# A change to a kernel

A Trainium2 kernel in Tile. Each change is traced through the code before it is run; then its result is given, and at the end why.

## The inputs

From the reference program:

~~~python
D_MODEL = 1024
BATCH = 1
SEQ = 1024
DEPTH = 1
DEC_BATCH = 8
DEC_SEQ = 8
PAST_LEN = 8192
PAGE_SIZE = 128
D_FF = 2816
POOL_WINDOWS = (2, 4, 8, 16)
N_POOL_GROUPS = 4
POOL_WIDTH = D_MODEL
POOL_GROUP = POOL_WIDTH // N_POOL_GROUPS
POOL_HIST = 16 - 1
SSD_EXPAND = 2
D_INNER = SSD_EXPAND * D_MODEL
SSD_HEAD_DIM = 64
N_SSD_HEADS = D_INNER // SSD_HEAD_DIM
N_SSD_GROUPS = 4
HEADS_PER_GROUP = N_SSD_HEADS // N_SSD_GROUPS
D_STATE = 128
CONV_WIDTH = 4
BC_DIM = N_SSD_GROUPS * D_STATE
CONV_DIM = D_INNER + 2 * BC_DIM
CHUNK = 128
N_BRANCHES = 2
IN_PROJ_DIM = POOL_WIDTH + D_INNER + CONV_DIM + N_SSD_HEADS + N_BRANCHES * D_MODEL
EPS = 1e-6
kernel_name = 'hybrid_pool_ssd_macaron_step'
~~~

The reference program's inputs, by name, type and shape:

~~~text
x_prompt: float32 [1, 1024, 1024]
x_sample: float32 [8, 8, 1024]
state_pool: float32 [1, 8, 15, 1024]
state_conv: float32 [1, 8, 3, 3072]
state_ssm: float32 [1, 8, 32, 64, 128]
norm_ffn1: float32 [1, 1024]
ffn1_w_in: float32 [1, 1024, 5632]
ffn1_w_out: float32 [1, 2816, 1024]
norm_mix: float32 [1, 1024]
w_in: float32 [1, 1024, 8224]
pool_w_group: float32 [1, 4, 256, 256]
pool_scale: float32 [1, 1024]
pool_w_out: float32 [1, 1024, 1024]
conv_w: float32 [1, 4, 3072]
conv_b: float32 [1, 3072]
dt_bias: float32 [1, 32]
a_log: float32 [1, 32]
d_skip: float32 [1, 32]
ssd_norm: float32 [1, 2048]
ssd_w_out: float32 [1, 2048, 1024]
w_o: float32 [1, 1024, 1024]
norm_ffn2: float32 [1, 1024]
ffn2_w_in: float32 [1, 1024, 5632]
ffn2_w_out: float32 [1, 2816, 1024]
norm_final: float32 [1024]
~~~

## The kernel

This version passes the check below. Parts that the changes do not touch are left out, as marked.

~~~python
from contextlib import ExitStack
import concourse.bass as bass
import concourse.tile as tile
from concourse import mybir
from concourse.masks import make_identity
from concourse._compat import with_exitstack
F32 = mybir.dt.float32
F32R = mybir.dt.float32r
I32 = mybir.dt.int32
AF = mybir.ActivationFunctionType
ALU = mybir.AluOpType
P = 128
D = 1024
KD = D // P
FF = 2816
NFF = FF // P
SEQ = 1024
NB, NT = 8, 8
NS = NB * NT
EPS = 1e-6
HIST = 15
CH = 128
NH, NG, HPG, HD, DS = 32, 4, 8, 64, 128
CONVD = 3072
OFF_U, OFF_Z, OFF_X, OFF_B, OFF_C = 0, 1024, 3072, 5120, 5632
OFF_DT, OFF_G0, OFF_G1 = 6144, 6176, 7200
HALVES = (0, 1)
NTOK = (512, 576)
PIECES = (((0, 512),), ((0, 288), (288, 576)), ((0, 256),), ((256, 576),))
HALF_OF = (0, 1, 1, 1)
NPAIR = (256, 288)
N_ACT, N_PAIR, N_BIG, N_PD = 42, 8, 3, 4
N_RAW, N_W = 6, 3
N_FX, N_S, N_PDF = 17, 4, 6
N_PLAIN, N_APART = (3, 2), 1
N_GATE = (6, 4)
PRODUCTS = (("1", 0), ("2", 1), ("6", 0), ("5", 2), ("7", 0), ("3", 2), ("4", 0))
N_FP = 4
STEP = (5.0, 3.8)
STEP_S = 1.0
POST, RIPE = 1.0, 3.0
GP = (1.5, 1.2)
HN_AT, HN_PACE = 25.0, 2.0
MP = 2.0
R_WAIT0 = 3.5
R_WAIT = 0.5
F_Y = 0.5
X1_AT = 4.0
T_AT, T_PACE = 2.0, 1.5
TURN_AT, CONST_AT = 60.0, 40.0
HP, HP_ST, HP_EV, HP_SC = 40, 0, 60, 80
SETS = (((0,), (1,), (2,), (3,)), ((0, 1), (2,), (3,)))
PART_AT, PART_W, PART_PACE = 20.0, 4.0, 3.0
@with_exitstack
def tile_hybrid_pool_ssd_macaron(
    ctx: ExitStack,
    tc: tile.TileContext,
    x_prompt, x_sample, state_pool, state_conv, state_ssm,
    norm_ffn1, ffn1_w_in, ffn1_w_out, norm_mix, w_in, pool_w_group, pool_scale, pool_w_out,
    conv_w, conv_b, dt_bias, a_log, d_skip, ssd_norm, ssd_w_out, w_o,
    norm_ffn2, ffn2_w_in, ffn2_w_out, norm_final,
    c_tri, c_strict, c_tri_s, c_strict_s, c_bsel, c_invcnt,
    y_prompt, y_sample, new_pool_p, new_conv_p, new_ssm_p, new_pool_s, new_conv_s, new_ssm_s,
):
    nc = tc.nc
    V, S, T, G = nc.vector, nc.scalar, nc.tensor, nc.gpsimd
    dma = nc.sync.dma_start
    cp = ctx.enter_context(tc.tile_pool(name="const", bufs=1))
    sp = ctx.enter_context(tc.tile_pool(name="work", bufs=2))
    dp = ctx.enter_context(tc.tile_pool(name="dram", bufs=1, space=bass.MemoryType.DRAM))
    uid = [0]
    def nm(s):
        uid[0] += 1
        return f"{s}_{uid[0]}"
    def act(shape=(P, 576), dt=F32, name="a"):
        return sp.tile(list(shape), dt, tag="act", bufs=N_ACT, name=nm(name))
    def pair(n, name="hl"):
        t = sp.tile([P, 2, 576], F32R, tag="pair", bufs=N_PAIR, name=nm(name))
        return t[:, 0, :n], t[:, 1, :n], t
    stage = {}
    def open_stage(name, npd):
        st = ExitStack()
        stage["p"] = st.enter_context(tc.tile_pool(name=name, bufs=2))
        stage["ps"] = st.enter_context(tc.tile_pool(name=name + "_psum", bufs=8, space=bass.MemoryType.PSUM))
        stage["npd"], stage["name"] = npd, name
        return st
    def big(dt=F32, name="b"):
        return stage["p"].tile([P, 4, 576], dt, tag="big", bufs=N_BIG, name=nm(name))
    def small(shape, name="s", bufs=2, dt=F32, pool=None):
        return (pool or stage["p"]).tile(list(shape), dt, tag=name, bufs=bufs, name=nm(name))
    def fx(dt=F32, name="x"):
        if stage["name"] == "mix":
            return act((P, 576), dt, name)
        return stage["p"].tile([P, 592], dt, tag="fx", bufs=N_FX, name=nm(name))
    def psum(tag="ps", name="ps"):
        npd = stage["npd"]
        return stage["ps"].tile([P, 512], F32, tag=tag, bufs=npd if tag == "pd" else 8 - npd, name=nm(name))
# ... lines 98 to 100 left out
        def __init__(self, gen, delay):
            self.gen, self.due, self.done = gen, pe[0] + delay, False
        def step(self):
            try:
                self.due = pe[0] + (next(self.gen) or 0.0)
            except StopIteration:
                self.done = True
                chains.remove(self)
    def start(gen, delay=0.0):
        c = Chain(gen, delay)
        chains.append(c)
        return c
    def later(delay, fn):
        def g():
            fn()
            return
            yield
        return start(g(), delay)
    def hold_back(d):
        for c in chains:
            c.due += d
    def finish(c):
        while not c.done:
            c.step()
    def tick():
        while chains:
            c = min(chains, key=lambda q: q.due)
            if c.due > pe[0]:
                return
            c.step()
    def mm(out, lhsT, rhs, start=True, stop=True, free=False):
        T.matmul(out, lhsT, rhs, start=start, stop=stop, skip_group_check=free)
        pe[0] += max(out.free_size(), 64) / 2400.0 * (1 if rhs.dtype == F32R else 4)
    def tr(out, in_, idn):
        T.transpose(out, in_, idn)
        pe[0] += 0.107
    def const(shape, src, name):
        t = cp.tile(list(shape), F32, tag=name, name=name)
        nc.scalar.dma_start(t, src)
        return t
    ident = cp.tile([P, P], F32, tag="ident", name="ident")
    make_identity(nc, ident)
    ones = cp.tile([P, P], F32, tag="ones", name="ones")
    G.memset(ones, 1.0)
    mhalf = cp.tile([P, 8], F32, tag="mhalf", name="mhalf")
    G.memset(mhalf, -0.5)
    rows = []
    def row_vec(src1d, n):
        rows.append((src1d, n))
        return sum(r[1] for r in rows[:-1])
# ... lines 151 to 161 left out
    cols = cp.tile([P, nr], F32, tag="cols", name="cols")
    def load_cols(lo_, hi_):
        rt = act((P, P), name="rows")
        at = 0
        for src, n in rows:
            if lo_ <= at < hi_:
                (dma if lo_ else nc.scalar.dma_start)(rt[at - lo_ : at - lo_ + n, :], src.rearrange("(k p) -> k p", p=P))
            at += n
        yield 8
        pt = psum("ps", "prow")
        tr(pt[:, : hi_ - lo_], rt[: hi_ - lo_, :], ident[: hi_ - lo_, : hi_ - lo_])
        V.tensor_copy(cols[:, lo_:hi_], pt[:, : hi_ - lo_])
    tri = cp.tile([P, P], F32, tag="tri", name="tri")
    strict = cp.tile([P, P], F32, tag="strict", name="strict")
    tri_s = cp.tile([NS, NS], F32, tag="tri_s", name="tri_s")
    strict_s = cp.tile([NS, NS], F32, tag="strict_s", name="strict_s")
    bsel = cp.tile([NS, NB], F32, tag="bsel", name="bsel")
    bsel3 = cp.tile([96, 4], F32, tag="bsel3", name="bsel3")
    invcnt = cp.tile([P, 16], F32, tag="invcnt", name="invcnt")
    dtb = cp.tile([NH, 1], F32, tag="dtb", name="dtb")
    Abc = cp.tile([P, NH], F32, tag="Abc", name="Abc")
    Dcol = cp.tile([P, 16], F32, tag="Dcol", name="Dcol")
    hp = [0]
    late = []
    def load_consts():
        yield from load_cols(nr0, nr1)
        yield from load_cols(nr1, nr)
        for t, src in ((tri, c_tri), (strict, c_strict), (tri_s, c_tri_s), (strict_s, c_strict_s), (bsel, c_bsel),
                       (invcnt, c_invcnt.partition_broadcast(P)), (dtb, dt_bias[0].rearrange("(h o) -> h o", o=1)),
                       (Abc, a_log[0].partition_broadcast(P))):
            hold(t, late[1][:1, 0, :1])
            dma(t, src)
        dsk = d_skip[0].rearrange("(q h) -> h q", h=2)
        for hh in range(2):
            hold(Dcol[hh * HD :], late[1][hh * HD : hh * HD + 1, 0, :1])
            dma(Dcol[hh * HD : (hh + 1) * HD, :], dsk[hh].partition_broadcast(HD))
        for i in range(3):
            hold(bsel3[i * 32 :], late[1][i * 32 : i * 32 + 1, 0, :1])
            dma(bsel3[i * 32 : (i + 1) * 32, :], c_bsel[0:32, 0:4])
        yield 12
        S.activation(Abc, Abc, AF.Exp)
        V.tensor_scalar_mul(Abc, Abc, -1.0)
    xspill = [[dp.tile([P, NTOK[h]], F32, tag=f"xs{h}_{m}", name=f"xspill{h}_{m}") for m in range(KD)] for h in HALVES]
    accd = [[dp.tile([P, NTOK[h]], F32, tag=f"ac{h}_{m}", name=f"accd{h}_{m}") for m in range(KD)] for h in HALVES]
    acs_d = [dp.tile([4, NH, CH], F32, tag=f"acsd{h}", name=f"acsd{h}") for h in HALVES]
    acs_sd = dp.tile([NH, NS], F32, tag="acssd", name="acssd")
    cd_sd = dp.tile([NH, NB], F32, tag="cdsd", name="cdsd")
    dtd_sd = dp.tile([NS, NH], F32, tag="dtdsd", name="dtdsd")
    def spill(name, n):
        return [[dp.tile([P, NTOK[h]], F32, tag=f"{name}{h}_{k}", name=f"{name}{h}_{k}") for k in range(n)] for h in HALVES]
    convd, zd, gd, dhd, dld = (spill(*a) for a in (("cv", 24), ("zd", 16), ("gd", 16), ("dh", KD), ("dl", KD)))
    xnd = [dp.tile([P, NTOK[0]], F32, tag=f"xn{k}", name=f"xnd{k}") for k in range(KD)]
    dtp = [dp.tile([P, 576], F32, tag=f"dtp{h}", name=f"dtp{h}") for h in HALVES]
    ahead = {}
    def hold(t, src):
        G.tensor_copy(t[:1, :1], src)
    def load_w(w, k0, nk, c0, ncol=P, behind=None, keep=False):
        if (k0, c0) in ahead:
            return ahead.pop((k0, c0))
        if (w.tensor.name, k0, c0) in parted:
            nth[0] += 1
            out = []
            for t, src in zip(("wh", "wl"), parted[w.tensor.name, k0, c0]):
                if nth[0] % 2:
                    o = sp.tile([P, 4 * P], F32, tag="wraw", bufs=N_RAW, name=nm(t)).bitcast(F32R)
                else:
                    o = sp.tile([P, 4 * P], F32R, tag=t, bufs=N_W, name=nm(t))
                o = o[:, : nk * P]
                dma(o.bitcast(F32), src)
                out.append(o.rearrange("p (k c) -> p k c", c=ncol))
            return tuple(out)
        raw, wh, wl = (sp.tile([P, 4 * P], d, tag=t, bufs=n, name=nm(t))[:, : nk * ncol]
                       for t, d, n in (("wraw", F32, N_RAW), ("wh", F32R, N_W), ("wl", F32R, N_W)))
        if behind is not None:
            hold(raw, behind)
        dma(raw.rearrange("p (k c) -> p k c", c=ncol),
            w[k0 * P : (k0 + nk) * P, c0 : c0 + ncol].rearrange("(k p) c -> p k c", p=P))
        with tc.high_priority(hp[0]):
            S.activation(wh, raw, AF.Copy)
            V.tensor_tensor(wl, raw, wh.bitcast(F32), op=ALU.subtract)
        if keep:
            to = [dp.tile([P, nk * P], F32, tag=nm("part"), name=nm("part")) for _ in range(2)]
            for a, b in zip(to, (wh, wl)):
                dma(a, b.bitcast(F32))
            parted[w.tensor.name, k0, c0] = to
        return wh.rearrange("p (k c) -> p k c", c=ncol), wl.rearrange("p (k c) -> p k c", c=ncol)
    parted, nth = {}, [0]
    def part(w, chunks, wait=PART_W, pace=PART_PACE):
        for k0, nk, c0 in chunks:
            t = fx(name="pr")[:, : nk * P]
            dma(t.rearrange("p (k c) -> p k c", c=P),
                w[k0 * P : (k0 + nk) * P, c0 : c0 + P].rearrange("(k p) c -> p k c", p=P))
            yield wait
            a = fx(F32R, "ph")[:, : nk * P]
            split(t, a, t.bitcast(F32R))
            to = [dp.tile([P, nk * P], F32, tag=nm("part"), name=nm("part")) for _ in range(2)]
            dma(to[0], a.bitcast(F32))
            dma(to[1], t)
            parted[w.tensor.name, k0, c0] = to
            yield pace
    def products(out, Wh, Wl, kk, cs, xs, k, nk):
        for ps_, (W, lo_) in enumerate(((Wh, False), (Wh, True), (Wl, False))):
            for (h, fh, fl), pts in zip(xs, out):
                X = (fl if lo_ else fh)[k]
                for pt, (a, b) in zip(pts, PIECES[h]):
                    mm(pt[:, : b - a], W[:, kk, cs], X[:, a:b],
                       start=(k == 0 and ps_ == 0), stop=(k == nk - 1 and ps_ == 2))
    def banks(xs, tag, name):
        return [[psum(tag, name) for _ in PIECES[x[0]]] for x in xs]
    def dense(w, rk0, nk, c0, xs, tag="pd", name="pd", keep=False):
        out = banks(xs, tag, name)
        for kb in range(0, nk, 4):
            n4 = min(4, nk - kb)
            wh, wl = load_w(w, rk0 + kb, n4, c0, keep=keep and xs[0][0] == 0)
            for kk in range(n4):
                products(out, wh, wl, kk, slice(0, P), xs, kb + kk, nk)
                tick()
        return out
    def dense2(w, rk0, c0, xs, tags=("pd", "pd"), name="pd"):
        wh, wl = load_w(w, rk0, 2, c0, 2 * P)
        for j in range(2):
            out = banks(xs, tags[j], name)
            for k in range(2):
                products(out, wh, wl, k, slice(j * P, (j + 1) * P), xs, k, 2)
            yield out
            tick()
    def split(src, hi, lo, scale=1.0):
        S.activation(hi, src, AF.Identity, scale=scale)
        if isinstance(scale, float) and scale == 1.0:
            V.tensor_tensor(lo, src, hi.bitcast(F32), op=ALU.subtract)
        else:
            V.scalar_tensor_tensor(lo, src, scale, hi.bitcast(F32), op0=ALU.mult, op1=ALU.subtract)
    def rsqrt(r, ss):
        G.tensor_tensor(r, ss, mhalf[: ss.shape[0], : ss.shape[1]], op=ALU.pow)
    def along(out, r, i, n=P):
        tr(out, r[:n, i : i + 1].broadcast_to([n, P]), ident[:n, :n])
    def rstd(tiles, h, count, out, pace=1.0):
        N = NTOK[h]
# ... lines 300 to 311 left out
        pt = psum("ps", "pss")
# ... lines 313 to 334 left out
        yield 1.5
    def scaled(out, pts, h, r):
        for pt, (a, b) in zip(pts, PIECES[h]):
            V.tensor_tensor(out[:, a:b], pt[:, : b - a], r[:, a:b], op=ALU.mult)
    def func(out, pts, h, f, scale=1.0):
        for pt, (a, b) in zip(pts, PIECES[h]):
            S.activation(out[:, a:b], pt[:, : b - a], f, scale=scale)
    def wino_weights(w, ka, kb, nk, ca, cb, raws=None):
        if raws is None:
            raws = wino_raw(w, ka, kb, nk, ca, cb)
        a11, a12, a21, a22 = raws
        def add(a, b, op, name):
            t = stage["p"].tile([P, 4 * P], F32, tag="wsum", bufs=N_S, name=nm(name))[:, : nk * P]
            with tc.high_priority(hp[0]):
                G.tensor_tensor(t, a, b, op=op)
            return t
        def parts(a):
            wh, wl = (sp.tile([P, 4 * P], F32R, tag=t, bufs=N_W, name=nm(t))[:, : nk * P] for t in ("wh", "wl"))
            with tc.high_priority(hp[0]):
                S.activation(wh, a, AF.Copy)
                V.tensor_tensor(wl, a, wh.bitcast(F32), op=ALU.subtract)
            return wh.rearrange("p (k c) -> p k c", c=P), wl.rearrange("p (k c) -> p k c", c=P)
        yield parts(a11)
        yield parts(a12)
        s1 = add(a21, a22, ALU.add, "s1")
        s2 = add(s1, a11, ALU.subtract, "s2")
        yield parts(s2)
        yield parts(s1)
        s3 = add(a11, a21, ALU.subtract, "s3")
        yield parts(s3)
        s4 = add(a12, s2, ALU.subtract, "s4")
        yield parts(s4)
        yield parts(a22)
    def wino_raw(w, ka, kb, nk, ca, cb):
        out = []
        for k0, c0 in ((ka, ca), (kb, ca), (ka, cb), (kb, cb)):
            raw = sp.tile([P, 4 * P], F32, tag="wraw", bufs=N_RAW, name=nm("wraw"))[:, : nk * P]
            dma(raw.rearrange("p (k c) -> p k c", c=P), w[k0 * P : (k0 + nk) * P, c0 : c0 + P].rearrange("(k p) c -> p k c", p=P))
            out.append(raw)
        return out
    def wino(weights, nk, xs, after, beside=True):
        banks = [[None] * 3 for _ in xs]
        for (p, b), (wh, wl) in zip(PRODUCTS, weights):
            for i, (h, X) in enumerate(xs):
                n = NPAIR[h]
                new = banks[i][b] is None
                if new:
                    banks[i][b] = psum("pd", "pw" + p)
                out = banks[i][b][:, :n]
                if h == 0 and beside:
                    both = banks[i][b].rearrange("p (a b) -> p a b", a=2)
                    for k in range(nk):
                        x = X[p][k]
                        mm(both, wh[:, k, :], x, start=new and k == 0, stop=False, free=True)
                        mm(out, wl[:, k, :], x[:, 0, :], start=False, stop=k == nk - 1, free=True)
                    after(p, i, banks[i])
                    tick()
                    continue
                for k in range(nk):
                    xh, xl = X[p][k] if h else (X[p][k][:, 0, :], X[p][k][:, 1, :])
                    for j, (W, x) in enumerate(((wh, xh), (wh, xl), (wl, xh))):
                        mm(out, W[:, k, :], x, start=new and k == 0 and j == 0, stop=k == nk - 1 and j == 2, free=True)
                after(p, i, banks[i])
                tick()
    def combine(h, xn, hi, lo, hl, X, pace):
        n = NPAIR[h]
        f, s_ = slice(0, n), slice(n, 2 * n)
# ... lines 402 to 405 left out
        def sub(out, a, b):
            G.tensor_tensor(out, a, b, op=ALU.subtract)
        def put(src, p, a=None, b=None):
            both = None
            if a is None:
                t = act((P, 576), F32R, "X")
                a, b = t[:, f], t[:, s_]
                both = t[:, : 2 * n].rearrange("p (a b) -> p a b", a=2)
            S.activation(a, src, AF.Copy)
            V.tensor_tensor(b, src, a.bitcast(F32), op=ALU.subtract)
            X[p].append((a, b) if h else both)
# ... lines 417 to 434 left out
    def ffn_in(wi, ff, xs):
        out = {}
        def after0(p, i, bk):
            A, B, C = bk
            n = NPAIR[0]
            f, s_ = slice(0, n), slice(n, 2 * n)
            if p == "1":
                out[i] = o = {"g": fx(name="g"), "t": fx(name="t"), "v": fx(name="v")}
                S.copy(o["t"][:, : 2 * n], A)
                return
            g, t, v = out[i]["g"], out[i]["t"], out[i]["v"]
            def halves(o, x):
                G.tensor_tensor(o, x[:, f], x[:, s_], op=ALU.add)
            if p == "2":
                V.tensor_tensor(g[:, : 2 * n], B, t[:, : 2 * n], op=ALU.add)
                halves(g[:, f], g)
                if len(xs) > 1:
                    S.activation(g[:, f], g[:, f], AF.Silu)
            elif p == "6":
                S.copy(v[:, : 2 * n], A)
                if len(xs) == 1:
                    tc.keep_in_program_order(S.activation(g[:, f], g[:, f], AF.Silu))
            elif p == "5":
                S.copy(t[:, : 2 * n], C)
            elif p == "7":
                V.tensor_tensor(t[:, : 2 * n], A, t[:, : 2 * n], op=ALU.add)
                halves(t[:, f], t)
            elif p == "3":
                V.tensor_tensor(v[:, : 2 * n], C, v[:, : 2 * n], op=ALU.add)
                halves(g[:, s_], v)
                S.activation(g[:, s_], g[:, s_], AF.Silu)
            else:
                S.copy(t[:, s_], A[:, s_])
                V.tensor_tensor(t[:, s_], A[:, f], t[:, s_], op=ALU.add)
                V.tensor_tensor(g[:, f], g[:, f], t[:, s_], op=ALU.mult)
                G.tensor_tensor(g[:, s_], g[:, s_], t[:, f], op=ALU.mult)
                dma(hdram[0][ff], g[:, : 2 * n])
        def after(p, i, bk):
            h = xs[i][0]
            if h == 0:
                return after0(p, i, bk)
            n = NPAIR[h]
            A, B, C = (b[:, :n] if b is not None else None for b in bk)
            if p == "1":
                t = fx(name="t")
                out[i] = o = {"g": fx(name="g"), "t1": t[:, :n], "t5": t[:, :n], "t2": t[:, n : 2 * n]}
                S.copy(o["t1"], A)
                return
            o = out[i]
            g1, g2 = o["g"][:, :n], o["g"][:, n : 2 * n]
            if p == "2":
                V.tensor_tensor(g1, B, o["t1"], op=ALU.add)
                S.activation(g1, g1, AF.Silu)
            elif p == "6":
                S.copy(o["t2"], A)
            elif p == "5":
                S.copy(o["t5"], C)
            elif p == "7":
                V.tensor_tensor(o["t5"], A, o["t5"], op=ALU.add)
            elif p == "3":
                V.tensor_tensor(g2, C, o["t2"], op=ALU.add)
                S.activation(g2, g2, AF.Silu)
            else:
                V.tensor_tensor(g1, g1, A, op=ALU.mult)
                G.tensor_tensor(g2, g2, o["t5"], op=ALU.mult)
                dma(hdram[h][ff], o["g"][:, : 2 * n])
        wino(wino_weights(wi, 0, 4, 4, ff * P, FF + ff * P), 4, xs, after)
    def ffn_in_plain(wi, ff, x):
        h = x[0]
        g = fx(name="g")
        pg, pu = banks([x], "pd", "pg")[0], banks([x], "pd", "pu")[0]
        for kb in (0, 4):
            ws = [load_w(wi, kb, 4, c0 + ff * P) for c0 in (0, FF)]
            for kk in range(4):
                for pts, (wh, wl) in zip((pg, pu), ws):
                    products([pts], wh, wl, kk, slice(0, P), [x], kb + kk, KD)
                    tick()
        func(g, pg, h, AF.Silu)
        for pt, (a, b) in zip(pu, PIECES[h]):
            V.tensor_tensor(g[:, a:b], g[:, a:b], pt[:, : b - a], op=ALU.mult)
        dma(hdram[h][ff], g[:, : NTOK[h]])
    def operands(prep, plain):
        X, behind = [{}, {}], []
        for h in HALVES:
            finish(prep[h][0])
            x = prep[h][1][0]
            gen = combine(h, x[3], x[1], x[2], x[4], X[h], T_PACE)
            def first(gen):
                for p in gen:
                    if p is None:
                        return
                    yield p
            c = start(first(gen), T_AT)
            plain(x[:3])
            behind.append(start(rest(c, gen)))
        for c in behind:
            finish(c)
        return X
    def ffn(wi, wo, prep, after, half=None, side=None):
        def plain(x):
            for ff in range(N_PLAIN[x[0]]):
                ffn_in_plain(wi, ff, x)
        X = operands(prep, plain)
        if side:
            side = start(side, PART_AT)
        for ff in range(N_PLAIN[1], N_PLAIN[0]):
            ffn_in(wi, ff, [(1, X[1])])
        for ff in range(N_PLAIN[0], NFF - N_APART):
            ffn_in(wi, ff, [(h, X[h]) for h in HALVES])
        for h in HALVES:
            for ff in range(NFF - N_APART, NFF):
                ffn_in(wi, ff, [(h, X[h])])
        if side:
            finish(side)
        for h in HALVES:
            N = NTOK[h]
            parts = [], []
            for k in range(NFF):
                own = k < 4 if h == 0 else not half and k >= NFF - 2
                if 4 <= k < 4 + N_PAIR and (h == 0 or half):
                    a, t, _ = pair(576, "hp")
                    t = t.bitcast(F32)
                else:
                    t, a = (fx(d, n_) if own else act((P, 576), d, n_) for d, n_ in ((F32, "hr"), (F32R, "hh")))
                t = t[:, :N]
                dma(t, hdram[h][k])
                split(t, a[:, :N], t.bitcast(F32R))
                parts[0].append(a)
                parts[1].append(t.bitcast(F32R))
            xt = []
            for ms in ((0, 1),) + tuple((m,) for m in range(2, KD)):
                po = [banks([(h,)], "pd", "po")[0] for _ in ms]
                for kb in range(0, NFF, 4):
                    n4 = min(4, NFF - kb)
                    for m, pts in zip(ms, po):
                        wh, wl = load_w(wo, kb, n4, m * P)
                        for kk in range(n4):
                            products([pts], wh, wl, kk, slice(0, P), [(h, *parts)], kb + kk, NFF)
                            tick()
                for m, pts in zip(ms, po):
                    x_ = fx(name="x")
                    dma(x_[:, :N], xspill[h][m])
                    for pt, (a, b) in zip(pts, PIECES[h]):
                        V.scalar_tensor_tensor(x_[:, a:b], pt[:, : b - a], 0.5, x_[:, a:b], op0=ALU.mult, op1=ALU.add)
                    xt.append(x_)
                if half and ms[-1] == KD // 2 - 1:
                    half(h, xt)
            after(h, xt)
    def rest(c, gen):
        finish(c)
        yield from gen
    hdram = [[dp.tile([P, NTOK[h]], F32, tag=f"hd{h}_{k}", name=f"hd{h}_{k}") for k in range(NFF)] for h in HALVES]
    def blocks_of(h):
        bl = [(x_prompt[0, (4 * h + i) * P : (4 * h + i + 1) * P, :], i * P, P) for i in range(4)]
        if h == 1:
            bl.append((x_sample.rearrange("b t d -> (b t) d"), 512, NS))
        return bl
    def load_x(h, out):
        N = NTOK[h]
        blocks = blocks_of(h)
        nb = len(blocks)
        ss = small((P, 4, 5), "xss", 2)
        if h == 1:
            G.memset(ss, 1.0)
        raws = []
        for src, _, c in blocks:
            raws.append([])
            for q in range(2):
                t = act((P, 512), name="xin")
                if h == 1:
                    hold(t, late[0][:1, 0, :1])
                dma(t[:c, :], src[:, q * 512 : (q + 1) * 512])
                raws[-1].append(t)
        late.append(ss)
        yield X1_AT if h else 0.2
        for i, (_, c0, c) in enumerate(blocks):
            for q in range(2):
                junk = act((P, 512), name="junk")
                S.activation(junk[:c], raws[i][q][:c], AF.Square, accum_out=ss[:c, q, i : i + 1])
            yield 0.5
        v = ss[:, 0, :nb]
# ... lines 616 to 621 left out
        for i, (_, c0, c) in enumerate(blocks):
# ... lines 623 to 660 left out
    def norm_parts(xt, h, gi, out, pace=1.0, away=None):
        N = NTOK[h]
# ... lines 663 to 679 left out
    prep1m = [None, None]
    def after1(h, xt):
        o = []
        if h == 0:
# ... lines 684 to 694 left out
    def mix_dt(h, xs):
        N = NTOK[h]
        nch = 4 + h
        n = nch * NH
        pd = dense(W, 0, KD, OFF_DT, xs, name="pdt")[0]
        dfm = fx(name="dfm")[:NH, :N]
        for pt, (a, b) in zip(pd, PIECES[h]):
# ... lines 702 to 766 left out
    uhist = cp.tile([P, KD, HIST], F32, tag="uhist", name="uhist")
    chist = cp.tile([P, 24, 3], F32, tag="chist", name="chist")
    W = w_in[0]
    BASE = {"c": OFF_X, "u": OFF_U, "z": OFF_Z, "g": OFF_G0}
    BEFORE = {"c": 3, "u": HIST, "z": 0, "g": 0}
    work, hists, poster, hurry = [], {}, [None], [False]
    def post(gen):
        work.append((pe[0] + RIPE, gen))
    def post_gate(h, i, x):
        S.activation(x, x, AF.Tanh, scale=0.5)
        dma(gd[h][i], x)
        yield POST
    def post_z(h, i, x):
        S.activation(x, x, AF.Silu)
        dma(zd[h][i], x)
        yield POST
    def post_conv(h, ct, raw, new):
        N = NTOK[h]
        t = fx(name="ct")
        parts = [(t[:, :512], lambda j: raw[:, j : j + 512])]
# ... lines 787 to 805 left out
    def post_u(h, k, raw, smp):
        N = NTOK[h]
# ... lines 808 to 851 left out
    def done(kind, i, h, raw):
        H, N = BEFORE[kind], NTOK[h]
# ... lines 854 to 878 left out
    def ct0(i):
        return 16 + i % 4 if i >= 16 else i // 2
# ... lines 881 to 904 left out
    def proj_pair(kind, ia, ib, xs):
        H, c0 = BEFORE[kind], BASE[kind]
# ... lines 907 to 914 left out
            def turn():
                for q, i in enumerate((ia, ib)):
                    smp = fx(name="urs")[:, :552].rearrange("p (q b r) -> p q b r", q=3, b=NB)
                    smp = [smp[:, q_] for q_ in range(3)]
                    pt = psum("ps", "puh")
                    tr(pt[:, :120], t[:120, q * P : (q + 1) * P], ident[:120, :120])
                    S.copy(smp[0][:, :, :HIST], pt[:, :120].rearrange("p (b r) -> p b r", r=HIST))
                    hists["u", i] = smp
            later(6.0, turn)
        def after(p, i, bk):
            h = xs[i][0]
            n = NPAIR[h]
            f, s_ = slice(0, n), slice(n, 2 * n)
            if p == "1":
                new = act if len(xs) == 1 else fx
                out[i] = {"a": new(name="ra"), "b": new(name="rb")}
            o = out[i]
            a, b = o["a"], o["b"]
            af, as_, bf, bs = a[:, H : H + n], a[:, H + n : H + 2 * n], b[:, H : H + n], b[:, H + n : H + 2 * n]
            A, B, C = bk
            with tc.high_priority(HP):
                leave(p, h, n, o, af, as_, bf, bs, A, B, C)
            if p == "3":
                done(kind, ia, h, a)
            elif p == "4":
                done(kind, ib, h, b)
        def leave(p, h, n, o, af, as_, bf, bs, *bk):
            A, B, C = (x[:, :n] if x is not None else None for x in bk)
# ... lines 943 to 957 left out
    def in_proj(prep):
        dts = []
        def plain(x):
            h = x[0]
            dts.append(mix_dt(h, [x]))
            for i in range(N_GATE[h]):
                pg = dense(W, 0, KD, OFF_G0 + i * P, [x], name="pg0")[0]
                t = fx(name="t0")
                func(t, pg, h, AF.Tanh, 0.5)
                dma(gd[h][i], t[:, : NTOK[h]])
        X = operands(prep, plain)
        both = [(h, X[h]) for h in HALVES]
        last = [False]
        def worker():
            while work or not last[0]:
                if work and (last[0] or hurry[0] or work[0][0] <= pe[0]):
                    yield from work.pop(0)[1]
                else:
                    yield 1.0
# ... lines 977 to 981 left out
        for g in range(NG):
            for kind, ia, ib in (("c", 16 + g, 20 + g), ("c", 4 * g, 4 * g + 1), ("c", 4 * g + 2, 4 * g + 3),
                                 ("u", 2 * g, 2 * g + 1), ("z", 4 * g, 4 * g + 1), ("z", 4 * g + 2, 4 * g + 3)):
                proj_pair(kind, ia, ib, both)
        ahead_d = [{}, {}]
        for h, k in ((0, 0), (0, 1), (1, 0), (1, 1), (0, 2), (0, 3)):
            ahead_d[h][k] = load_d(h, k)
        for i in range(N_GATE[1], N_GATE[0], 2):
            proj_pair("g", i, i + 1, both[1:])
        last[0] = True
        for c_ in dts + [split_so, c]:
            finish(c_)
        dma(new_pool_s[0, :, 0:7, :], state_pool[0, :, 8:HIST, :])
        return ahead_d
    def load_d(h, k):
        out = []
        for src in (dhd, dld):
            t = act((P, NTOK[h]), F32R, "d")
            dma(t.bitcast(F32), src[h][k])
            out.append(t)
        return out
    st = open_stage("ffn1", N_PDF)
    finish(start(load_cols(0, nr0)))
    prep1 = [(start(load_x(h, o)), o) for h, o in ((0, []), (1, []))]
    for _ in range(5):
        prep1[0][0].step()
    for kb in (0, 4):
        for c0 in (0, FF):
            ahead[kb, c0] = load_w(wi1, kb, 4, c0, behind=late[0][:1, 0, :1] if kb else None)
    prep1[1][0].step()
    def turn():
        for h in HALVES:
            yield from turn_x(h)
    start(turn(), TURN_AT)
    start(load_consts(), CONST_AT)
    hp[0] = HP
    out01 = [(kb, min(4, NFF - kb), m * P) for m in (0, 1) for kb in range(0, NFF, 4)]
    so_chunks = [(g * 4, 4, m * P) for g in range(NG) for m in range(KD)]
    def side():
        yield from part(ffn1_w_out[0], out01)
        yield from part(ffn2_w_in[0], [(kb, 4, c0 + ff * P) for ff in range(N_PLAIN[0]) for kb in (0, 4) for c0 in (0, FF)])
        yield from part(w_o[0], [(kb, 4, m * P) for m in range(KD) for kb in (0, 4)])
    ffn(wi1, ffn1_w_out[0], prep1, after1, side=side())
    ahead_d = in_proj(prep1m)
    st.close()
# ... lines 1027 to 1029 left out
    def reload(h):
        t = []
        for m in range(KD):
            x_ = act((P, NTOK[h]), name="xr")
            dma(x_, xspill[h][m])
            t.append(x_)
        return t
    def pool_branch():
        f = [([None] * KD, [None] * KD) for h in HALVES]
        d = ahead_d
        def fetch_d(gi):
            for h in HALVES:
                for k in (2 * gi, 2 * gi + 1):
                    if k not in d[h]:
                        d[h][k] = load_d(h, k)
        fetch_d(0)
        for gi in range(4):
            if gi < 3:
                fetch_d(gi + 1)
            wh, wl = load_w(wg[gi], 0, 2, 0, 2 * P)
            xs = [(h, *zip(*(d[h].pop(k) for k in (2 * gi, 2 * gi + 1)))) for h in HALVES]
            for j in range(2):
                m = gi * 2 + j
# ... lines 1053 to 1081 left out
    def spread(Bf, xs4):
        out = []
        for i in range(2):
            tok = slice(512 + 32 * i, 544 + 32 * i)
            xr = act((P, 5, 96), name="xr")
            S.copy(xr[:, :4, :].rearrange("p j (r t) -> p j r t", r=3), xs4[:, :, tok].unsqueeze(2).broadcast_to([P, 4, 3, 32]))
            S.copy(xr[:, 4, :].rearrange("p (r t) -> p r t", r=3), Bf[:, tok].unsqueeze(1).broadcast_to([P, 3, 32]))
            out.append(xr)
        return out
# ... lines 1091 to 1107 left out
    def ssd_a(h, g, c, Bf, Cf, xs4, dts, h0s):
        dt, acs, dtd, cd, cdp = dts
        smp = c == 4
        L = NS if smp else CH
# ... lines 1112 to 1170 left out
    UNITS = [(pr, bh) for bh in range(2) for pr in range(4)]
    def load_state(g, u):
        gp = g * 4 + u[0]
        t = act((P, 4, P), name="h0")
        dma(t, state_ssm[0, u[1] * 4 : u[1] * 4 + 4, 2 * gp : 2 * gp + 2].rearrange("b h p n -> (h p) b n"))
        return t
# ... lines 1177 to 1186 left out
            def turn(h0):
                pt = psum("ps", "ph0T")
                for b in range(4):
                    tr(pt[:, b * P : (b + 1) * P], h0[:, b, :], ident)
                hT = act((P, 4, P), name="h0T")
                S.copy(hT.rearrange("p b n -> p (b n)"), pt)
                return hT
# ... lines 1194 to 1228 left out
        py = psum("ps", "pyd")
# ... lines 1230 to 1290 left out
    def gating(h, g, y4, zs, out):
        N = NTOK[h]
# ... lines 1293 to 1310 left out
    def fetch(h, g):
        N = NTOK[h]
        Bf, Cf = (small((P, 576), "bc", 4)[:, :N] for _ in range(2))
        xs4 = big(name="xs4")
        dma(Bf, convd[h][16 + g])
        dma(Cf, convd[h][20 + g])
        for j in range(4):
            dma(xs4[:, j, :N], convd[h][4 * g + j])
        return Bf, Cf, xs4
# ... lines 1320 to 1334 left out
    def scan():
        todo = [(h, g) for h in HALVES for g in range(NG)]
        dts = [fetch_dts(0)]
        cur = fetch(*todo[0])
        for i, (h, g) in enumerate(todo):
            if (h, g) == (0, 1):
                dts.append(fetch_dts(1))
            nxt = fetch(*todo[i + 1]) if i + 1 < len(todo) else None
            yn, zs = [], []
            yield from ssd_group(h, g, *cur, dts[h], zs)
            gated[h, g] = start(gating(h, g, cur[2], zs, yn), GP[1]), yn
            cur = nxt
    cs = start(scan())
    cs.step()
    def scanned(h, g):
        while (h, g) not in gated:
            cs.step()
        finish(gated[h, g][0])
        return gated[h, g][1][0]
    def ynorm(h, gs):
        ys = [scanned(h, g) for g in gs]
        return h, sum((y[1] for y in ys), []), sum((y[2] for y in ys), [])
# ... lines 1357 to 1369 left out
    def merge(h, gs, acc):
        N = NTOK[h]
        t1 = [None] * KD
        merged = [0]
        def head():
            for m in range(KD):
                t1[m], ac = act((P, N), name="t1"), act((P, N), name="ac")
                dma(t1[m], gd[h][KD + m])
                dma(ac, accd[h][m])
                yield MP
                V.scalar_tensor_tensor(acc[m], t1[m], 1.0, acc[m], op0=ALU.add, op1=ALU.mult)
                G.tensor_tensor(acc[m], acc[m], ac, op=ALU.add)
                merged[0] += 1
# ... lines 1383 to 1399 left out
    def out_proj(h, mh, ml):
        N = NTOK[h]
        out = []
        for ms in ((0, 1),) + tuple((m,) for m in range(2, KD)):
# ... lines 1404 to 1423 left out
    prep2 = []
# ... lines 1425 to 1434 left out
        x1 = out_proj(h, *mhl)
# ... lines 1436 to 1442 left out
    parts = (prompt[:4], prompt[4:] + [sample])
    def turn_out(g, q, i, tag="ps"):
        h, _, c0, n = parts[g][i]
        pt = psum(tag, "ptf")
        for k in range(4):
            tr(pt[:n, k * P : (k + 1) * P], xf[g][q * 4 + k][:, c0 : c0 + n], ident)
        junk, t = fx(name="junk")[:, :512], act((P, 512), name="xtok")
        S.activation(junk[:n], pt[:n], AF.Square, accum_out=fss[g][:n, q, i : i + 1])
        V.tensor_tensor(t[:n], pt[:n], nfb[q][:n], op=ALU.mult)
        heads[g].append(t)
    def final_head(g):
        if not nfb:
            for q in range(2):
                nfb.append(act((P, 512), name="nfb"))
                dma(nfb[q], norm_final[q * 512 : (q + 1) * 512].partition_broadcast(P))
        fss.append(small((P, 4, 6), "fss", 2, pool=sp))
        if g == 1:
            G.memset(fss[g], 1.0)
        yield 1.0
        for i in range(len(parts[g])):
            turn_out(g, 0, i)
            yield 0.7 if g else 1.5
    def final(g):
        nb = len(parts[g])
        if g == 0:
            yield F_Y
        for i in range(nb):
            turn_out(g, 1, i, "pd" if g == 1 and i % 2 else "ps")
            if g == 0:
                yield F_Y
        ss = fss[g]
        V.tensor_tensor(ss[:, 0, :nb], ss[:, 0, :nb], ss[:, 1, :nb], op=ALU.add)
        V.tensor_scalar(ss[:, 0, :nb], ss[:, 0, :nb], 1.0 / D, EPS, op0=ALU.mult, op1=ALU.add)
        rsqrt(ss[:, 2, :nb], ss[:, 0, :nb])
        for i, (_, dst, c0, n) in enumerate(parts[g]):
            for q in range(2):
                t = heads[g][q * nb + i]
                if (2 * i + q) % 5 < 2:
                    S.activation(t[:n], t[:n], AF.Copy, scale=ss[:n, 2, i : i + 1])
                else:
                    V.tensor_scalar_mul(t[:n], t[:n], ss[:n, 2, i : i + 1])
                dma(dst[:, q * 512 : (q + 1) * 512], t[:n])
            if g == 0:
                yield 0.1
    fss = []
    heads = ([], [])
    fin = []
    xf = []
    def half2(g, xt):
        xf.append(xt)
        fin.append(start(final_head(g)))
    def after2(g, xt):
        finish(fin[-1])
        fin.append(start(final(g)))
    ffn(ffn2_w_in[0], ffn2_w_out[0], prep2, after2, half=half2, side=part(ffn2_w_out[0], out01))
    for c in fin:
        finish(c)
    st.close()
_INS = ['x_prompt', 'x_sample', 'state_pool', 'state_conv', 'state_ssm', 'norm_ffn1', 'ffn1_w_in',
        'ffn1_w_out', 'norm_mix', 'w_in', 'pool_w_group', 'pool_scale', 'pool_w_out', 'conv_w', 'conv_b',
        'dt_bias', 'a_log', 'd_skip', 'ssd_norm', 'ssd_w_out', 'w_o', 'norm_ffn2', 'ffn2_w_in',
        'ffn2_w_out', 'norm_final']
_OUTS = [((1, 1024, 1024), 'float32'), ((8, 8, 1024), 'float32'), ((1, 1, 15, 1024), 'float32'),
         ((1, 1, 3, 3072), 'float32'), ((1, 1, 32, 64, 128), 'float32'), ((1, 8, 15, 1024), 'float32'),
         ((1, 8, 3, 3072), 'float32'), ((1, 8, 32, 64, 128), 'float32')]
def _constants():
    import numpy as np
    i = np.arange(128)
    tri = (i[:, None] <= i[None, :]).astype(np.float32)
    strict = (i[:, None] > i[None, :]).astype(np.float32)
    j = np.arange(64)
    same = j[:, None] // 8 == j[None, :] // 8
    tri_s = (same & (j[:, None] <= j[None, :])).astype(np.float32)
    strict_s = (same & (j[:, None] > j[None, :])).astype(np.float32)
    bsel = (j[:, None] // 8 == np.arange(8)[None, :]).astype(np.float32)
    inv = (1.0 / np.arange(1, 17)).astype(np.float32)
    return {"tri": tri, "strict": strict, "tri_s": tri_s, "strict_s": strict_s, "bsel": bsel, "invcnt": inv}
def kernel(**inputs):
    import numpy as _np
    import concourse.bacc as _bacc
    import concourse.tile as _tile
    from concourse import mybir as _mybir
    from concourse.bass_utils import run_bass_kernel_spmd as _run
    nc = _bacc.Bacc("TRN2", target_bir_lowering=False, num_devices=1)
    arrays, args = {}, []
    named = [(n, _np.ascontiguousarray(inputs[n])) for n in _INS] + list(_constants().items())
    for name, a in named:
        arrays[f"in_{name}_dram"] = a
        args.append(nc.dram_tensor(f"in_{name}_dram", a.shape, _mybir.dt.from_np(a.dtype), kind="ExternalInput").ap())
    for i, (shape, dtype) in enumerate(_OUTS):
        dt = _mybir.dt.from_np(_np.dtype(dtype))
        args.append(nc.dram_tensor(f"out_{i}_dram", shape, dt, kind="ExternalOutput").ap())
# ... lines 1535 to 1539 left out
~~~

## The check

Each version is built for the chip and then run in the instruction-level simulator with its race detector on. The run must end, and the outputs must be finite and agree with the reference within bounds. A version can fail by a data race, a semaphore race, a deadlock, NaN or inf, wrong values, a read of memory that it has not written, or a refusal by the build. The simulator fills memory that was never written with NaN and refuses most reads of bytes that still belong to an earlier tile. Tile gives a tile its slot at its first write; tiles of one tag take their slots in the order in which the code first writes them, while other ready work may be reordered; a deadlock over slots is found when the kernel is built.

## Change 1, to the kernel above

~~~diff
--- before.py
+++ after.py
@@ -40,7 +40,7 @@
 STEP_S = 1.0
 POST, RIPE = 1.0, 3.0
 GP = (1.5, 1.2)
-HN_AT, HN_PACE = 25.0, 2.0
+HN_AT, HN_PACE = 3.0, 2.0
 MP = 2.0
 R_WAIT0 = 3.5
 R_WAIT = 0.5
@@ -51,6 +51,17 @@
 HP, HP_ST, HP_EV, HP_SC = 40, 0, 60, 80
 SETS = (((0,), (1,), (2,), (3,)), ((0, 1), (2,), (3,)))
 PART_AT, PART_W, PART_PACE = 20.0, 4.0, 3.0
+NKK, NQ, NA = NFF // 2, 272, 32
+ORDER2 = "2517436"
+BLOCKS2 = {"1": ((0, 0), (1, 1)), "2": ((0, 1), (1, 1)), "3": ((0, 0),), "4": ((1, 1),), "5": ((0, 0), (1, 0)),
+           "6": ((0, 1), (0, 0)), "7": ((1, 0), (1, 1))}
+MINUS2 = "67"
+INTO2 = {"1": ((0, 0, 1), (1, 1, 1)), "2": ((1, 0, 1), (1, 1, -1)), "3": ((0, 1, 1), (1, 1, 1)),
+         "4": ((0, 0, 1), (1, 0, 1)), "5": ((0, 0, -1), (0, 1, 1)), "6": ((1, 1, 1),), "7": ((0, 0, 1),)}
+IN_PAIRS = "214"
+LO_POOL = "36"
+X_AT, X_PACE = 5.0, 2.2
+SUM_PACE = 1.5
 @with_exitstack
 def tile_hybrid_pool_ssd_macaron(
     ctx: ExitStack,
@@ -468,7 +479,7 @@
                 V.tensor_tensor(t[:, s_], A[:, f], t[:, s_], op=ALU.add)
                 V.tensor_tensor(g[:, f], g[:, f], t[:, s_], op=ALU.mult)
                 G.tensor_tensor(g[:, s_], g[:, s_], t[:, f], op=ALU.mult)
-                dma(hdram[0][ff], g[:, : 2 * n])
+                produced(ff, 0, g)
         def after(p, i, bk):
             h = xs[i][0]
             if h == 0:
@@ -497,7 +508,7 @@
             else:
                 V.tensor_tensor(g1, g1, A, op=ALU.mult)
                 G.tensor_tensor(g2, g2, o["t5"], op=ALU.mult)
-                dma(hdram[h][ff], o["g"][:, : 2 * n])
+                produced(ff, h, o["g"])
         wino(wino_weights(wi, 0, 4, 4, ff * P, FF + ff * P), 4, xs, after)
     def ffn_in_plain(wi, ff, x):
         h = x[0]
@@ -513,6 +524,44 @@
         for pt, (a, b) in zip(pu, PIECES[h]):
             V.tensor_tensor(g[:, a:b], g[:, a:b], pt[:, : b - a], op=ALU.mult)
         dma(hdram[h][ff], g[:, : NTOK[h]])
+        produced(ff, h, None)
+    made, summing = {}, []
+    def produced(ff, h, g):
+        made[ff, h] = g
+        kk, odd = divmod(ff, 2)
+        if odd and all((2 * kk + i, q) in made for i in range(2) for q in HALVES):
+            summing.append(start(sums(kk), SUM_PACE))
+    def sums(kk):
+        t = {}
+        for i in range(2):
+            for h in HALVES:
+                g = made.pop((2 * kk + i, h))
+                if g is None:
+                    g = fx(name="gr")
+                    dma(g[:, : NTOK[h]], hdram[h][2 * kk + i])
+                    yield 2.0
+                t[i, h] = g
+        e0, e1, o0, o1 = t[0, 0], t[0, 1], t[1, 0], t[1, 1]
+        a, s, b0, b1, n = slice(0, 512), slice(512, 512 + NA), slice(NA, NA + 512), slice(NA + 512, 2 * NA + 512), 2 * NQ
+        def both(p, out, x0, x1, y, op):
+            G.tensor_tensor(out[:, a], x0[:, a], y[:, b0], op=op)
+            G.tensor_tensor(out[:, s], x1[:, :NA], y[:, b1], op=op)
+            dma(xq[p][kk], out[:, :n])
+        dma(xq["2"][kk][:, a], e0[:, a])
+        dma(xq["2"][kk][:, s], e1[:, :NA])
+        dma(xq["5"][kk], o1[:, NA : NA + n])
+        both("6", fx(name="s6"), e0, e1, e1, ALU.add)
+        yield SUM_PACE
+        both("7", fx(name="s7"), o0, o1, o1, ALU.add)
+        yield SUM_PACE
+        both("1", fx(name="s1"), e0, e1, o1, ALU.add)
+        yield SUM_PACE
+        G.tensor_tensor(o0[:, a], o0[:, a], e0[:, a], op=ALU.subtract)
+        G.tensor_tensor(o0[:, s], o1[:, :NA], e1[:, :NA], op=ALU.subtract)
+        dma(xq["4"][kk], o0[:, :n])
+        yield SUM_PACE
+        G.tensor_tensor(e1[:, NA : NA + n], e1[:, NA : NA + n], o1[:, NA : NA + n], op=ALU.subtract)
+        dma(xq["3"][kk], e1[:, NA : NA + n])
     def operands(prep, plain):
         X, behind = [{}, {}], []
         for h in HALVES:
@@ -546,43 +595,94 @@
                 ffn_in(wi, ff, [(h, X[h])])
         if side:
             finish(side)
-        for h in HALVES:
-            N = NTOK[h]
-            parts = [], []
-            for k in range(NFF):
-                own = k < 4 if h == 0 else not half and k >= NFF - 2
-                if 4 <= k < 4 + N_PAIR and (h == 0 or half):
+        second(wo, after, half)
+    def second_weights(wo, p, kp, n2, m0):
+        raws = []
+        for x, y in BLOCKS2[p]:
+            raw = sp.tile([P, 4 * P], F32, tag="wraw", bufs=N_RAW, name=nm("wraw"))[:, : n2 * 2 * P]
+            c0 = (4 * y + m0) * P
+            dma(raw.rearrange("p (k c) -> p k c", c=2 * P),
+                wo.rearrange("(k t p) c -> p t k c", t=2, p=P)[:, x, kp : kp + n2, c0 : c0 + 2 * P])
+            raws.append(raw)
+        with tc.high_priority(hp[0]):
+            if len(raws) > 1:
+                s = stage["p"].tile([P, 4 * P], F32, tag="wsum", bufs=N_S, name=nm("ws"))[:, : n2 * 2 * P]
+                G.tensor_tensor(s, raws[0], raws[1], op=ALU.subtract if p in MINUS2 else ALU.add)
+            else:
+                s = raws[0]
+            wh, wl = (sp.tile([P, 4 * P], F32R, tag=t, bufs=N_W, name=nm(t))[:, : n2 * 2 * P] for t in ("wh", "wl"))
+            S.activation(wh, s, AF.Copy)
+            V.tensor_tensor(wl, s, wh.bitcast(F32), op=ALU.subtract)
+        return [t.rearrange("p (k c) -> p k c", c=2 * P) for t in (wh, wl)]
+    def second(wo, after, half):
+        X, C = {p: [] for p in ORDER2}, {}
+        n = 2 * NQ
+        def fetch_x(p, kks, pace):
+            for kk in kks:
+                if p in IN_PAIRS and kk < N_PAIR:
                     a, t, _ = pair(576, "hp")
                     t = t.bitcast(F32)
                 else:
-                    t, a = (fx(d, n_) if own else act((P, 576), d, n_) for d, n_ in ((F32, "hr"), (F32R, "hh")))
-                t = t[:, :N]
-                dma(t, hdram[h][k])
-                split(t, a[:, :N], t.bitcast(F32R))
-                parts[0].append(a)
-                parts[1].append(t.bitcast(F32R))
-            xt = []
-            for ms in ((0, 1),) + tuple((m,) for m in range(2, KD)):
-                po = [banks([(h,)], "pd", "po")[0] for _ in ms]
-                for kb in range(0, NFF, 4):
-                    n4 = min(4, NFF - kb)
-                    for m, pts in zip(ms, po):
-                        wh, wl = load_w(wo, kb, n4, m * P)
-                        for kk in range(n4):
-                            products([pts], wh, wl, kk, slice(0, P), [(h, *parts)], kb + kk, NFF)
+                    t, a = act((P, 576), F32, "hr"), act((P, 576), F32R, "hh")
+                dma(t[:, :n], xq[p][kk])
+                S.activation(a[:, :n], t[:, :n], AF.Identity)
+                (G if p in LO_POOL else V).tensor_tensor(t[:, :n].bitcast(F32R), t[:, :n], a[:, :n].bitcast(F32), op=ALU.subtract)
+                X[p].append((a, t.bitcast(F32R)))
+                yield pace
+        def residual(ms):
+            for m in ms:
+                for h in HALVES:
+                    C[m, h] = fx(name="x")
+                    dma(C[m, h][:, : NTOK[h]], xspill[h][m])
+                yield 1.0
+        def add(pt, m, side, c, sign):
+            if side:
+                to = [(1, NA + NQ * c, 0, NQ)]
+            else:
+                to = [(0, 0, 0, NQ)] if c == 0 else [(0, NQ, 0, NQ - NA), (1, 0, NQ - NA, NA)]
+            for h, at, of, w in to:
+                o = C[m, h][:, at : at + w]
+                V.scalar_tensor_tensor(o, pt[:, of : of + w], 0.5 * sign, o, op0=ALU.mult, op1=ALU.add)
+        finish(start(fetch_x(ORDER2[0], range(NKK - 1), 0.0)))
+        ahead = start(fetch_x(ORDER2[0], range(NKK - 1, NKK), 0.0))
+        for at, p in enumerate(ORDER2):
+            finish(ahead)
+            if at + 1 < len(ORDER2):
+                last = at + 2 == len(ORDER2)
+                ahead = start(fetch_x(ORDER2[at + 1], range(NKK), 1.6 if last else X_PACE), 14.0 if last else X_AT)
+            for m0 in (0, 2):
+                pts = [[psum("pd", "po") for _ in range(2)] for _ in range(2)]
+                for kp in range(0, NKK, 2):
+                    n2 = min(2, NKK - kp)
+                    W2 = second_weights(wo, p, kp, n2, m0)
+                    for j in range(2):
+                        for k in range(n2):
+                            xh, xl = X[p][kp + k]
+                            for i, (w, x) in enumerate(((0, xh), (0, xl), (1, xh))):
+                                for c in range(2):
+                                    mm(pts[j][c][:, :NQ], W2[w][:, k, j * P : (j + 1) * P], x[:, c * NQ : (c + 1) * NQ],
+                                       start=kp + k == 0 and i == 0, stop=kp + k == NKK - 1 and i == 2)
                             tick()
-                for m, pts in zip(ms, po):
-                    x_ = fx(name="x")
-                    dma(x_[:, :N], xspill[h][m])
-                    for pt, (a, b) in zip(pts, PIECES[h]):
-                        V.scalar_tensor_tensor(x_[:, a:b], pt[:, : b - a], 0.5, x_[:, a:b], op0=ALU.mult, op1=ALU.add)
-                    xt.append(x_)
-                if half and ms[-1] == KD // 2 - 1:
-                    half(h, xt)
-            after(h, xt)
+                    if at == 0 and kp == 2:
+                        while summing:
+                            finish(summing.pop())
+                        res = start(residual(range(4, KD) if m0 == 0 else range(4)))
+                if at == 0:
+                    finish(res)
+                with tc.high_priority(HP_EV):
+                    for j in range(2):
+                        for c in range(2):
+                            for y, side, sign in INTO2[p]:
+                                add(pts[j][c], 4 * y + m0 + j, side, c, sign)
+            if p == "4":
+                after(0, [C[m, 0] for m in range(KD)])
+            if p == "3" and half:
+                half(1, [C[m, 1] for m in range(KD)])
+        after(1, [C[m, 1] for m in range(KD)])
     def rest(c, gen):
         finish(c)
         yield from gen
+    xq = {p: [dp.tile([P, 2 * NQ], F32, tag=f"xq{p}_{k}", name=f"xq{p}_{k}") for k in range(NKK)] for p in ORDER2}
     hdram = [[dp.tile([P, NTOK[h]], F32, tag=f"hd{h}_{k}", name=f"hd{h}_{k}") for k in range(NFF)] for h in HALVES]
     def blocks_of(h):
         bl = [(x_prompt[0, (4 * h + i) * P : (4 * h + i + 1) * P, :], i * P, P) for i in range(4)]
@@ -1015,10 +1115,8 @@
     start(turn(), TURN_AT)
     start(load_consts(), CONST_AT)
     hp[0] = HP
-    out01 = [(kb, min(4, NFF - kb), m * P) for m in (0, 1) for kb in range(0, NFF, 4)]
     so_chunks = [(g * 4, 4, m * P) for g in range(NG) for m in range(KD)]
     def side():
-        yield from part(ffn1_w_out[0], out01)
         yield from part(ffn2_w_in[0], [(kb, 4, c0 + ff * P) for ff in range(N_PLAIN[0]) for kb in (0, 4) for c0 in (0, FF)])
         yield from part(w_o[0], [(kb, 4, m * P) for m in range(KD) for kb in (0, 4)])
     ffn(wi1, ffn1_w_out[0], prep1, after1, side=side())
@@ -1489,12 +1587,20 @@
     fin = []
     xf = []
     def half2(g, xt):
+        finish(fin[-1])
         xf.append(xt)
         fin.append(start(final_head(g)))
     def after2(g, xt):
+        if g == 0:
+            def whole():
+                xf.append(xt)
+                yield from final_head(0)
+                yield from final(0)
+            fin.append(start(whole(), 2.0))
+            return
         finish(fin[-1])
         fin.append(start(final(g)))
-    ffn(ffn2_w_in[0], ffn2_w_out[0], prep2, after2, half=half2, side=part(ffn2_w_out[0], out01))
+    ffn(ffn2_w_in[0], ffn2_w_out[0], prep2, after2, half=half2)
     for c in fin:
         finish(c)
     st.close()
~~~

### Trace

1. Hunks in order.
   - `HN_AT` drops from 25.0 to 3.0. New constants: `NKK=11, NQ=272, NA=32`, the seven-product tables, paces.
   - `after0`, `after`: the store to `hdram` becomes `produced(ff, h, g)`, which keeps the fx tile. `ffn_in_plain` still stores and calls `produced(ff, h, None)`.
   - New `produced`, `sums`: build seven operand combinations into DRAM tiles `xq[p][kk]`, using tag fx.
   - `ffn` tail replaced by `second`: tags wraw, wsum, wh, wl, pair, act, fx, PSUM tag pd.
   - `xq` allocated: 7×11 DRAM tiles of [128, 544].
   - `out01` and its `part` calls removed, in both ffn stages.
   - `half2`, `after2` reordered around `whole()`.

2. Is the product scheme right? Let A11, A12, A21, A22 be the weight blocks (0,0), (1,0), (0,1), (1,1) as (parity x, output half y), and let the operands be E0, E1, O0, O1.
   - Products: 1=(A11+A22)(E0+O1); 2=(A21+A22)E0; 3=A11(E1−O1); 4=A22(O0−E0); 5=(A11+A12)O1; 6=(A21−A11)(E0+E1); 7=(A12−A22)(O0+O1).
   - `INTO2` gives y0/side 0 = 1+4−5+7, y0/side 1 = 3+5, y1/side 0 = 2+4, y1/side 1 = 1−2+3+6. These are the standard sums, and the values are right.

3. Token geometry. Side 0 is half 0's 512 columns plus half 1's 0..31, together 544. Side 1 is half 1's 32..575, also 544. `b0` is 32..543 and `b1` is 544..575, so the end, 576, matches half 1's 576 columns. In `add`, side 0 with c=1 covers half 0 at 272 for width 240, then half 1 at 0 for width 32 taken from pt column 240. Side 1 starts at 32+272c. All 1088 columns are covered once.

4. In-place updates in `sums`. Product 4 overwrites o0 after 7 and 1 have read it. Its second line writes `o0[:, s]`, columns 512..543, from o1 and e1. Product 3 overwrites `e1[:, 32:576]` last, after 4 read `e1[:, :32]`. The code order is sound, and Tile orders these accesses.

5. Weights. `second_weights` loads [128, n2, 256] from `"(k t p) c -> p t k c"`. Row (k·2+t)·128+p matches parity t of ff block 2k+t. With kp=10, n2=1, giving 256 columns of a 512 tile. At most two wraw per call against 6 slots. Legal.

6. PSUM. Each (p, m0) takes four pd tiles, one bank each, of which 272 fp32 (1088 bytes) are used, against `N_PDF=6`. Each bank has a single group with one start, at kp=0, k=0, i=0, and one stop. No clash of zero regions follows. `scalar_tensor_tensor` has one PSUM tensor input, which VectorE allows.

7. Who writes `xq["2"][kk]` before its first read? The writer is the first segment of `sums(kk)`: `dma(xq["2"][kk][:, a], e0[:, a])` and the `s` counterpart. The reader is `dma(t[:, :n], xq[p][kk])` in `fetch_x`.
   - First trip, kk=0: both halves of ff 0 and 1 are plain. `produced(1, 1, None)` completes the set and starts `sums(0)`. It yields 2.0 four times on reloads, then writes. Tens of microseconds of matmul follow, so the write is traced long before `second`.
   - Middle trip, kk=9: ff 18 and 19. `produced(19, 1, g)` comes at the last product of `ffn_in(19)`. The chain is due 1.5 later, and `ffn_in(20)` ticks many times. Written in time.
   - Last trip, kk=10: ff 20 and 21. ff 21 is the apart block (`NFF - N_APART` = 21), run for h=0, then h=1. `produced(21, 0, g)` finds (21, 1) missing. `produced(21, 1, g)` runs in product "4", the last of `PRODUCTS`, of the last `ffn_in`. It does `start(sums(10), SUM_PACE)`, so due = pe[0]+1.5.

8. Does anything step `sums(10)` before the reader? The `tick()` after that product returns at `if c.due > pe[0]`, because pe[0] has not moved since the start; due times of other chains do not change this one's. `finish(side)` steps only the side chain, whose `part` holds no `mm`, so pe[0] stays. `hold_back` can only raise due.
   - Then `second` begins: `finish(start(fetch_x(ORDER2[0], range(NKK - 1), 0.0)))` steps only that chain, for kk 0..9.
   - `ahead = start(fetch_x(ORDER2[0], range(NKK - 1, NKK), 0.0))` is followed, with no matmul or tick between, by the loop's first line at at=0, `finish(ahead)`.
   - That traces the read of `xq["2"][10]`. `sums(10)` has not traced one instruction.

9. Could a later line close it? `while summing: finish(summing.pop())` stands under `if at == 0 and kp == 2`, after two weight blocks of matmuls. The ticks in kp=0 would step `sums(10)` at about 1.5 µs. Both come after the read in program order. Tile derives dependencies from traced order, so the later write becomes a write after this read, not its source. Nothing else writes `xq["2"][10]`; the tile is allocated once under its own tag. In the first ffn the read therefore finds memory that no instruction wrote.

10. Does the split of the last kk answer this? The separate `ahead` suggests the last operand was meant to wait for its sums, but the printed loop finishes it at once. No `step()` on the last `summing` entry appears. The question stays open as a failure.

11. Remaining places, briefly.
   - fx slots: 16 residual tiles `C[m, h]` against `N_FX=17`, plus one `junk`. `residual` starts after the sums finish, so the order fits, though `after1` and `norm_parts` are partly left out.
   - `half2` does `finish(fin[-1])`, so `whole()` has appended xf[0] before xf[1]. After product "3", y0 is complete for half 1, and `final_head(1)` reads only m 0..3. That closes.
   - After "4", both side 0 sums are complete (2, 5, 1, 7, 4 done), so `after(0, ...)` reads finished half 0 tiles.

12. Weighing. The one fault found is certain on every schedule, because it lies in the order of tracing: the load of `xq["2"][10]` is issued before its only writer. The simulator would meet unwritten bytes at that load. A build-time refusal of a tile read before its first write, or NaN reported downstream, are the lesser alternatives. The forecast is a failure by reading memory never written.

Verdict before the run: it reads memory that it has not written, or goes out of bounds (chance of passing: 5 in 100).

### Result

The version produced NaN or inf.

~~~text
NonfiniteError: xq2_10_284 has 69632 nan elements, 100%
~~~

## Trying a fix

Steps 8 and 9 found this fault. `xq2_10_284` is `xq["2"][10]`, and 69632 = 128 × 544 is the whole tile, hence 100%. The first segment of `sums(10)` must be traced before `finish(ahead)`; stepping `summing[-1]` supplies it in both ffn stages.

~~~diff
--- before.py
+++ after.py
@@ -645,4 +645,5 @@
                 V.scalar_tensor_tensor(o, pt[:, of : of + w], 0.5 * sign, o, op0=ALU.mult, op1=ALU.add)
         finish(start(fetch_x(ORDER2[0], range(NKK - 1), 0.0)))
+        summing[-1].step()
         ahead = start(fetch_x(ORDER2[0], range(NKK - 1, NKK), 0.0))
         for at, p in enumerate(ORDER2):
~~~

Both blocks 20 and 21 come from `ffn_in`, so the first step of `sums(10)` meets no reload yield and issues both stores into `xq["2"][10]` before the load. That chain is still unstepped there, so `step()` is valid. The rest still finishes at `kp == 2`. One `fx` tile, `s6`, is now requested slightly earlier. The chief risk is a hidden value or slot fault in the left-out normalisation lines; it weighs little. Chance of passing: 88 in 100.

The patched version passed the check.

The run confirms that stepping `summing[-1]` cures the fault, and that the residual and slot doubts do not fail in this version; the patched version was not run on a chip. The step puts only the first segment of `sums(10)` ahead of the last load, so the seven products and the delayed rest of the sums stay. By the printed code, and not run, `finish(summing[-1])` at the same place would also put the stores before the load, with more work issued ahead of it.

## Why change 1 failed

Tile takes dependencies from traced order, so a load traced before its only writer does not wait for it; the write is put after the load instead. Before the change the load took `hdram[h][k]`, whose store was traced when each block was made, with no delayed chain between.

On a chip, not run, the load would by inference take whatever the DRAM held, so the results could not be relied on.

The trace in hindsight. The verdict was right in cause. Steps 7 to 9 decided it, and step 10 rightly refused the split of the last kk as an answer; the missing `step()` that it names is what the patched version adds. Step 4 is false where it says "Product 4 overwrites o0 after 7 and 1 have read it": `both("1", ...)` reads e0, e1 and o1, so only 7 reads o0. The order it approved still holds. Step 12 ranked NaN reported downstream as a lesser alternative; the run did report NaN, but on the unwritten tile itself. Step 8 rests partly on unprinted chains; the result bears out that none stepped `sums(10)` in time. Step 11 left its slot order open behind left-out lines; the patched version passed, so no fault lay there.

To carry over. When a producer is turned into a delayed chain stepped by a clock of traced matmuls, check for every trip, and the last above all, that the segment which writes the consumer's data is traced before the consumer's load.
